# A change to a kernel

A Trainium2 kernel in raw Bass. Each change is traced through the code before it is run; then its result is given, and at the end why.

## The inputs

From the reference program:

~~~python
D_MODEL = 1024
BATCH = 1
SEQ = 512
DEPTH = 1
MIX_WIDTH = D_MODEL
ATT_WIDTH = MIX_WIDTH // 2
RWKV_WIDTH = MIX_WIDTH - ATT_WIDTH
HD_ATT = 64
H_ATT = ATT_WIDTH // HD_ATT
HD_RWKV = 64
H_RWKV = RWKV_WIDTH // HD_RWKV
Q_LORA = 256
KV_LATENT = 128
IDX_HEADS = 8
IDX_DIM = 64
TOPK_MAX = 256
Q_BLOCK = 128
NUM_BUCKETS = 32
MAX_DISTANCE = 128
DECAY_LORA = 64
AAA_LORA = 64
GATE_LORA = 160
GN_EPS = 64e-5
ATT_COLS = Q_LORA + KV_LATENT + IDX_DIM + IDX_HEADS
RWKV_COLS = 3 * RWKV_WIDTH + DECAY_LORA + AAA_LORA + GATE_LORA
IN_COLS = ATT_COLS + RWKV_COLS
D_FF = -(-8 * D_MODEL // 768) * 256
NORM_EPS = 1e-6
DEPTH_2 = 2
CHUNK = 64
RMS_EPS = 1e-6
D_FF_2 = 2816
POOL_WINDOWS = (2, 4, 8, 16)
POOL_GROUP = D_MODEL // 8
POOL_WIDTH = POOL_GROUP * len(POOL_WINDOWS)
FOX_HEADS = 8
FOX_HEAD_DIM = D_MODEL // (2 * FOX_HEADS)
FOX_WIDTH = FOX_HEADS * FOX_HEAD_DIM
AB_IN = POOL_WIDTH + 3 * FOX_WIDTH + FOX_HEADS
AB_MIX = POOL_WIDTH + FOX_WIDTH
MLA_HEADS = 16
MLA_V = 64
def setup_inputs(seed=0):
    out = dict(first_inputs(seed))
    for name, value in second_inputs(seed + 1).items():
        if name != "x":
            out[name + "_2"] = value
    return out
def setup_inputs(seed=0):
    import zlib
    import numpy as np
    out = dict(_drawn_inputs(seed))
    spreads = {}
    factors = {'mix_post_norm': 2.98,
     'ffn_post_norm': 3.696,
     'q_norm': 4.289,
     'kv_norm': 4.446,
     'idx_k_norm': 4.831,
     'w_decay_up': 8.0,
     'a0': 3.581,
     'k_k': 8.0,
     'k_a': 3.007,
     'ln_x_gain': 4.314,
     'ln_x_bias': 8.0,
     'mla_q_norm_2': 8.0,
     'mla_kv_norm_2': 8.0}
    for name, (base, spread) in spreads.items():
        noise = np.random.default_rng([zlib.crc32(name.encode()), seed]).standard_normal(out[name].shape)
        drawn = base * np.exp(spread * noise) if base else spread * noise
        out[name] = __import__('jax').numpy.asarray(drawn.astype(out[name].dtype))
    for name, factor in factors.items():
        out[name] = (out[name] * factor).astype(out[name].dtype)
    return out
~~~

## The kernel

This version passes the check below. Parts that the changes do not touch are left out, as marked.

~~~python
import math
from collections import namedtuple
from contextlib import ExitStack
import numpy as np
import concourse.bass as bass
from concourse import mybir
F32 = mybir.dt.float32
F32R = mybir.dt.float32r
I32 = mybir.dt.int32
ALU = mybir.AluOpType
ACT = mybir.ActivationFunctionType
AX = mybir.AxisListType
P = 128
T = 512
D = 1024
KD = D // P
# ... lines 17 to 46 left out
def columns(rows, base):
    at, out = base, {}
    for name, n in rows:
        out[name] = at
        at += n
    return out, at
COL, _end = columns(ROWS_A, 0)
_colb, PAR_W = columns(ROWS_B, P)
# ... lines 55 to 99 left out
        self.bank = [ctx.enter_context(nc.psum_tensor(f"bank{i}", [P, 512], F32)) for i in range(8)]
        self.loaded = [sem(f"chunk_loaded{i}") for i in range(RING)]
        self.tiles_done, self.high_done, self.low_done = sem("tiles_done"), sem("high_done"), sem("low_done")
# ... lines 103 to 128 left out
class SumOfSquares:
    def __init__(self, K, st, tag, src, dst, bank):
        self.K, self.src, self.dst, self.bank = K, src, dst, bank
        self.s_sq, self.s_add, self.s_sum = st.sems(f"{tag}_squared", f"{tag}_added", f"{tag}_summed")
    def square(self, k):
        self.K.nc.scalar.activation(self.dst[k], self.src[k], ACT.Square).then_inc(self.s_sq, 1)
# ... lines 135 to 143 left out
    def columns(self, pe):
        K, d = self.K, self.dst
        if len(d) > 2:
            pe.wait_ge(self.s_add, 1)
        pe.wait_ge(self.s_sq, len(d))
        for b in range(TB):
            last = product(pe, K.bank[self.bank][:, b:b + 1],
                           [(x[:, b * P:(b + 1) * P], K.k("ones")[:, 0:1]) for x in ([d[0], d[-1]] if len(d) > 1 else [d[0]])])
        last.then_inc(self.s_sum, 1)
    def preload(self):
        K = self.K
        K.nc.scalar.activation(K.warm[:, :], K.k("eps")[:, 0:1], ACT.Sqrt)
class Rstd:
    def __init__(self, K, st, tag, bank, out, width, sums=None):
        self.K, self.bank, self.out, self.width, self.sums = K, bank, out, width, sums
        self.col = st.sb(f"{tag}_root", [P, TB])
        self.value = K.bank[out][:, :]
        self.s_root, self.s_inv, self.s_out = st.sems(f"{tag}_root", f"{tag}_inverse", f"{tag}_spread")
    def root(self, act):
        K = self.K
        if self.sums:
            act.wait_ge(self.sums.s_sum, 1)
        K.nc.scalar.activation(self.col[:, :], K.bank[self.bank][:, 0:TB], ACT.Sqrt, bias=K.k("eps")[:, 0:1],
                               scale=1.0 / self.width).then_inc(self.s_root, 1)
    def invert(self, dve):
        dve.wait_ge(self.s_root, 1)
        self.K.nc.vector.reciprocal(self.col[:, :], self.col[:, :]).then_inc(self.s_inv, 1)
    def spread(self, pe):
        K = self.K
        pe.wait_ge(self.s_inv, 1)
        for b in range(TB):
            last = pe.matmul(K.bank[self.out][:, b * P:(b + 1) * P], self.col[:, b:b + 1].broadcast_to([P, P]), K.k("ident"),
                             start=True, stop=True)
        last.then_inc(self.s_out, 1)
# ... lines 178 to 181 left out
    def __init__(self, K, st, gain, exact=False):
        self.K, self.gain, self.exact = K, gain, exact
        self.s_sq, self.s_hh = st.sems("next_squared", "next_high")
    def scalar(self, k):
        K = self.K
# ... lines 187 to 191 left out
        K = self.K
# ... lines 193 to 196 left out
        K = self.K
# ... lines 198 to 201 left out
class PostNorm:
    def __init__(self, K, st, coef, acc):
        self.K, self.coef, self.acc = K, coef, acc
# ... lines 205 to 207 left out
    def squares(self, act):
        K = self.K
        for m in range(2):
            K.nc.scalar.activation(self.sq[:, m, :], K.h[:, KD - 2 + m, :], ACT.Square).then_inc(self.s_sq, 1)
# ... lines 212 to 220 left out
        K = self.K
# ... lines 222 to 229 left out
    def root(self, act):
        K = self.K
        act.wait_ge(self.s_sum, 1)
        K.nc.scalar.activation(self.col[:, :], K.bank[6][:, 0:TB], ACT.Sqrt, bias=K.k("eps")[:, 0:1], scale=1.0 / D).then_inc(self.s_root, 1)
# ... lines 234 to 237 left out
        K, v = self.K, self.K.nc.vector
# ... lines 239 to 243 left out
class Split:
    def __init__(self, K, st, first, norm=None, defer=None, post=None):
        self.K, self.nc, self.norm, self.defer = K, K.nc, norm, defer
# ... lines 247 to 253 left out
        if norm:
            self.s_h, = st.sems("normed")
            self.value, K.norm_value = K.norm_value, None
            if self.value is None:
                self.rstd = Rstd(K, st, "norm", K.sum_bank, 7, D)
# ... lines 259 to 266 left out
    def high(self, act, name, r, words=SLOT):
        K, s = self.K, self.K.plan.segments[name]
# ... lines 269 to 272 left out
        if n == self.pieces:
            for j in range(4):
                part = slice(j * words // 4, (j + 1) * words // 4)
                last = self.nc.scalar.copy(self.wh[:, n % 2, part], K.ring[:, n % RING, part]).then_inc(self.s_wh, 1)
            act.drain().then_inc(K.high_done, 1)
        else:
            self.nc.scalar.copy(self.wh[:, n % 2, 0:words], K.ring[:, n % RING, 0:words]).then_inc(K.high_done, 1)
    def low(self, dve, name, r, words=SLOT):
        K, s = self.K, self.K.plan.segments[name]
# ... lines 282 to 294 left out
        K, s = self.K, self.K.plan.segments[name]
# ... lines 296 to 300 left out
    def squares(self, act):
        if self.post:
            self.post.squares(act)
        if self.norm and self.rstd:
            self.rstd.root(act)
    def sums(self, pe):
        if self.post:
            self.post.sums(pe)
        if self.norm and self.rstd:
            self.rstd.spread(pe)
    def invert(self, dve):
        if self.post:
            self.post.add(dve)
        if self.norm and self.rstd:
            self.rstd.invert(dve)
    def features_scalar(self, act):
        K = self.K
        if self.norm:
            for k in range(KD):
                act.wait_ge(self.s_h, k + 1)
                self.nc.scalar.copy(self.hh[:, k, :], K.h[:, k, :]).then_inc(self.s_hh, 1)
# ... lines 322 to 333 left out
        K, v = self.K, self.nc.vector
# ... lines 335 to 354 left out
        K = self.K
        pe.wait_ge(self.s_add, 1)
        pe.matmul(K.bank[7][:, :], K.k("ones"), K.h[:, 0, :], start=True, stop=True).then_inc(self.s_sum, 1)
    def deferred_root(self, act):
        K = self.K
        if self.defer:
            act.wait_ge(self.s_sum, 1)
            K.nc.scalar.activation(K.rs[:, :], K.bank[7][:, :], ACT.Sqrt, bias=K.k("eps")[:, 0:1], scale=1.0 / D).then_inc(self.s_root, 1)
    def deferred_inverse(self, dve):
        K = self.K
# ... lines 365 to 368 left out
    def normed_vector(self, dve):
        K, v = self.K, self.nc.vector
        gain, shift = self.norm
# ... lines 372 to 384 left out
    def features_vector(self, dve, src, first_low):
        self.first_low = first_low
        if self.norm:
# ... lines 388 to 399 left out
        K = self.K
# ... lines 401 to 412 left out
    def feature(self, pe, k, wait, cols=slice(0, T)):
# ... lines 414 to 451 left out
    st = ExitStack()
# ... lines 453 to 462 left out
    st.sem = sem
    st.sb = lambda n, shape, dt=F32: st.enter_context(nc.sbuf_tensor(f"{name}_{n}", shape, dt))
    st.sems = lambda *ns: [sem(n) for n in ns]
# ... lines 466 to 476 left out
        return [(dst[:, 0:32], mu[0:1, 1792:1824])]
    if name == "idx_k_norm":
        return [(dst[:, 0:64], io[name]), (dst[:, 64:128], io[name])]
    if name == "ab_b_forget_2":
        return [(dst[:, 0:8], io[name])]
    ap = io[name]
    if name == "norm_ffn_2":
        return [(dst, ap.rearrange("a b (n p) -> (a b n) p", p=P))]
    if name == "r_k":
        return [(dst, ap.rearrange("a (n h) d -> (a n) (h d)", h=2))]
    if len(ap.shape) == 1:
        return [(dst, ap.rearrange("(n p) -> n p", p=P))]
    return [(dst, ap.rearrange("a (n p) -> (a n) p", p=P))]
class Modulation:
    def __init__(self, K, st, name, first):
        self.K, self.nc, self.name, self.first = K, K.nc, name, first
        self.seg = K.plan.segments[name]
        self.row = st.sb("row", [P, 2, WC])
        self.zero = st.sb("mod_zero", [P, WC])
        self.s_silu, self.s_row, self.s_turned, self.s_clear = st.sems("silu_c", "row_out", "row_turned", "mod_cleared")
    def tensor(self, pe, between=None):
        K, count = self.K, self.seg["count"]
        pe.wait_ge(self.s_clear, 1)
        for b in (6, 7):
            pe.matmul(K.bank[b][:, 0:WC], self.zero[:, 0:P], self.zero[:, :], start=True, stop=True)
        if self.first == 0:
            pe.wait_ge(self.s_silu, 1)
        def turn(r):
            pe.wait_ge(self.s_row, r + 1)
            for m in range(2):
                at = self.first + 2 * r + m
                last = pe.matmul(K.bank[5][:, at:at + 1], self.row[:, r % 2, m * P:(m + 1) * P], K.k("ones")[:, 0:1], start=True, stop=True)
            last.then_inc(self.s_turned, 1)
        for r in range(count):
            n = self.seg["n0"] + r
            pe.wait_ge(K.loaded[n % RING], 16 * (n // RING + 1))
            w = K.ring[:, n % RING, :].rearrange("p (k n) -> p k n", n=WC)
            for half in range(2):
                for g in range(4):
                    k = 4 * half + g
                    last = pe.matmul(K.bank[6 + r % 2][32 * g:32 * g + 1, 0:WC], K.coef[:, k:k + 1], w[:, k, :],
                                     start=half == 0, stop=half == 1)
            last.then_inc(K.tiles_done, 1)
            if r > 0:
                turn(r - 1)
            if between and r in between:
                between[r]()
        turn(count - 1)
    def silu(self):
        K = self.K
        self.nc.scalar.activation(K.coef[:, 0:8], K.par[:, COL["c"]:COL["c"] + 8], ACT.Silu).then_inc(self.s_silu, 1)
    def clear(self):
        self.nc.vector.memset(self.zero[:, :], 0.0).then_inc(self.s_clear, 1)
    def row_out(self, act, r):
        K = self.K
        act.wait_ge(K.tiles_done, self.seg["mark0"] + r + 1)
        self.nc.scalar.activation(self.row[:, r % 2, :], K.bank[6 + r % 2][:, 0:WC], ACT.Copy).then_inc(self.s_row, 1)
    def scalar(self, act):
        for r in range(self.seg["count"]):
            self.row_out(act, r)
    def vector(self, dve):
        K, v, mod, coef = self.K, self.nc.vector, self.K.mod, self.K.coef
        par = lambda name: K.par[:, COL[name]:COL[name] + KD]
        dve.wait_ge(self.s_turned, self.seg["count"])
        a, b = self.first, self.first + 2 * self.seg["count"]
        v.tensor_tensor(mod[:, a:b], K.bank[5][:, a:b], K.par[:, a:b], ALU.add)
        dve.drain()
        if self.first == 0:
            v.scalar_tensor_tensor(coef[:, 8:16], mod[:, 8:16], 1.0, par("mix_pre_norm"), ALU.add, ALU.mult)
        elif b == 48:
            v.tensor_tensor(coef[:, 16:24], mod[:, 16:24], par("mix_post_norm"), ALU.mult)
            v.scalar_tensor_tensor(coef[:, 24:32], mod[:, 32:40], 1.0, par("ffn_pre_norm"), ALU.add, ALU.mult)
            v.tensor_tensor(coef[:, 32:40], mod[:, 40:48], par("ffn_post_norm"), ALU.mult)
def start_stage(K):
    nc, io = K.nc, K.io
    with stage(K, "start") as st:
        rows = st.sb("rows", [P, 2, P])
        xin = st.sb("xin", [P, TB, D])
        s_ident, s_x, s_zero, s_a, s_b, s_par, s_xt, s_xv, s_xa = st.sems(
            "ident", "x_in", "zero", "rows_a_turned", "rows_b_turned", "par", "x_turned", "x_vector", "x_scalar")
# ... lines 557 to 563 stand in the diff
            at = n = 0
            for name, cnt in group:
                for dst, src in param_rows(io, name, cnt, rows, which, at):
                    e.dma_start(dst, src).then_inc(s_rows[which], 16)
                    n += 1
                at += cnt
            n_rows[which] = n
        with nc.Block() as block:
            @block.sync
            def _(sp):
                sp.dma_start(K.const[:, 0:early], io["const"][:, 0:early]).then_inc(s_ident, 16)
                K.stream(sp, RING)
                for t in range(TB):
                    sp.dma_start(xin[:, t, :], io["x"][0, t * P:(t + 1) * P, :]).then_inc(s_x, 16)
                rows_in(sp, 1, ROWS_B)
                K.stream(sp, K.plan.end("mod1") + RING)
                sp.dma_start(K.const[:, early:CONST_W], io["const"][:, early:CONST_W]).then_inc(K.const_in, 16)
            @block.scalar
            def _(act):
# ... lines 583 to 599 stand in the diff
                M.clear()
                dve.wait_ge(s_a, 1)
                nc.vector.tensor_copy(K.par[:, 0:N_A], K.bank[0][:, 0:N_A]).then_inc(s_par, 1)
                for k in range(0, KD, 2):
                    dve.wait_ge(s_xt, k + 1)
                    nc.vector.tensor_copy(K.x[:, k, :], K.bank[k % 4][:, :]).then_inc(s_xv, 1)
                dve.wait_ge(s_b, 1)
                nc.vector.tensor_copy(K.par[:, P:P + N_B], K.bank[0][:, 0:N_B])
                R.invert(dve)
                M.vector(dve)
            @block.gpsimd
            def _(pool):
                nxt.add(pool, nc.gpsimd)
            @block.tensor
            def _(pe):
                def turn_x(ks):
                    pe.wait_ge(s_x, 16 * TB)
                    for k in ks:
                        if k >= 4:
                            pe.wait_ge(s_xa if k % 2 else s_xv, k // 2 - 1)
                        for t in range(TB):
                            last = pe.transpose(K.bank[k % 4][:, t * P:(t + 1) * P], xin[:, t, k * P:(k + 1) * P], K.k("ident"))
                        last.then_inc(s_xt, 1)
                def turn_b():
                    pe.wait_ge(s_rows[1], 16 * n_rows[1])
                    pe.wait_ge(s_xv, 4)
                    pe.transpose(K.bank[0][:, 0:N_B], rows[0:N_B, 1, :], K.k("ident")[0:N_B, 0:N_B]).then_inc(s_b, 1)
                pe.wait_ge(s_ident, 16)
# ... lines 628 to 635 stand in the diff
    with stage(K, name) as st:
        sq = st.sb("sq", [P, sum(len(job[0]) for job in jobs), T])
        s_w, = st.sems("written")
        sums, rstds, at = [], [], 0
        for j, (tiles, width, _) in enumerate(jobs):
            sums.append(SumOfSquares(K, st, f"job{j}", tiles, [sq[:, at + i, :] for i in range(len(tiles))], j))
            rstds.append(Rstd(K, st, f"job{j}", j, 7 - j, width, sums[-1]))
            at += len(tiles)
        nxt = SumOfSquares(K, st, "next", tiles_of(K.x), tiles_of(K.h), 3) if carry else None
        fut = Ahead(K, st, ahead) if ahead else None
        with nc.Block() as block:
            @block.sync
            def _(sp):
                if loads:
                    loads(sp)
            @block.scalar
            def _(act):
                for s in sums:
                    for i in range(len(s.src)):
                        s.square(i)
                for r in rstds:
                    r.root(act)
                if carry:
                    for k in range(KD):
                        act.wait_ge(s_w, k + 1)
                        nxt.square(k)
                    nxt.preload()
                if fut:
                    for k in range(fut.DONE):
                        act.wait_ge(s_w, k + 1)
                        fut.scalar(k)
            @block.gpsimd
            def _(pool):
                if carry:
                    nxt.add(pool, nc.gpsimd)
                if fut:
                    fut.add(pool)
            @block.tensor
            def _(pe):
                for s in sums:
                    s.columns(pe)
                for r in rstds:
                    r.spread(pe)
                if carry:
                    nxt.columns(pe)
            @block.vector
            def _(dve):
                for s in sums:
                    s.add(dve, nc.vector)
                for r in rstds:
                    r.invert(dve)
                for r, (tiles, _, write) in zip(rstds, jobs):
                    dve.wait_ge(r.s_out, 1)
                    for i in range(len(tiles)):
                        write(i, r.value, dve).then_inc(s_w, 1)
                        if fut and i >= 2:
                            fut.vector(dve, i - 2)
        if carry:
            K.sum_bank = nxt.bank
def residual_norm(K, name, coef, ahead=None):
    v = K.nc.vector
    def write(i, rstd, dve):
        v.scalar_tensor_tensor(K.h[:, i, :], K.h[:, i, :], coef(i), rstd, ALU.mult, ALU.mult)
        dve.drain()
        return v.tensor_tensor(K.x[:, i, :], K.x[:, i, :], K.h[:, i, :], ALU.add)
    norm_stage(K, name, [(tiles_of(K.h), D, write)], carry=ahead is None, ahead=ahead)
def small_job(K, tiles, gains, width):
    return tiles, width, lambda i, rstd, dve: K.nc.vector.scalar_tensor_tensor(
        tiles[i], tiles[i], gains[i], rstd, ALU.mult, ALU.mult)
THIRDS = (4, 4, 3)
def ffn_chunk(g, u, d, c):
    t, r = divmod(c, 12)
    ups = 2 * THIRDS[t]
    if r < ups:
        return (g, u)[r % 2][:, :, (r // 2) * WC + 4 * WC * t:(r // 2 + 1) * WC + 4 * WC * t]
    return d[:, 8 * t:8 * t + ups, (r - ups) * WC:(r - ups + 1) * WC]
def ffn_stage(K, name, residual, norm=None, defer=None, ahead=None, exact=False, post=None, sums=None):
    nc, plan = K.nc, K.plan
    with stage(K, name) as st:
        S = Split(K, st, name, norm, defer, post)
# ... lines 716 to 719 left out
        nxt = Ahead(K, st, ahead, exact) if ahead else None
# ... lines 721 to 723 left out
        with nc.Block() as block:
# ... lines 725 to 759 left out
            def _(act):
                S.squares(act)
                S.high(act, name, 0)
                S.features_scalar(act)
                for t, c0, i0, steps in thirds:
                    for r in range(2 * steps + 4):
# ... lines 766 to 783 left out
                        if t == 2 and nxt and 2 * steps <= r < 2 * steps + 3:
                            for m in range(2):
                                k = 2 * (r - 2 * steps) + m
                                act.wait_ge(s_free, 16 + k + 1)
                                nxt.scalar(k)
# ... lines 789 to 793 left out
                if nxt or sums:
                    K.nc.scalar.activation(K.warm[:, :], K.k("eps")[:, 0:1], ACT.Sqrt)
            @block.vector
            def _(dve):
# ... lines 798 to 800 left out
                for t, c0, i0, steps in thirds:
                    for r in range(2 * steps + 4):
# ... lines 803 to 809 left out
                        if r >= 2 * steps:
                            d = r - 2 * steps
                            if t == 2 and nxt and d:
                                for m in range(2):
                                    nxt.vector(dve, 2 * d - 2 + m)
# ... lines 815 to 843 left out
            def _(pool):
# ... lines 845 to 852 left out
                if nxt:
                    nxt.add(pool)
# ... lines 855 to 859 left out
def linear_stage(K, name, tiles, banks=8, scalar=lambda t: t % 2 == 1, extra=None, src=None, norm=None, defer=None, ahead=None):
# ... lines 861 to 864 left out
    with stage(K, name) as st:
        S = Split(K, st, tiles[0][0], norm, defer)
        s_v, s_s = st.sems("vector_out", "scalar_out")
        nxt = Ahead(K, st, ahead) if ahead else None
# ... lines 869 to 878 left out
        with nc.Block() as block:
# ... lines 880 to 898 left out
            def evacuate(e, side, split):
                for n, (seg, j, words, members) in enumerate(chunks):
# ... lines 901 to 905 left out
                    for t in members:
                        at("at_scalar" if side else "at_vector", t)
                        if nxt and not side and t:
                            nxt.vector(e, t - 1)
# ... lines 910 to 914 left out
                        elif nxt:
                            e.wait_ge(s_v, t + 1)
                            nxt.scalar(t)
# ... lines 918 to 920 left out
            def _(act):
                S.squares(act)
# ... lines 923 to 925 left out
                if nxt:
# ... lines 927 to 939 left out
            def _(pool):
# ... lines 941 to 943 left out
                if nxt:
                    nxt.add(pool)
def copier(nc, dst, scale=None):
    def go(bank, engine):
        if engine == "scalar":
            return nc.scalar.copy(dst, bank) if scale is None else nc.scalar.activation(dst, bank, ACT.Copy, scale=scale)
        return nc.vector.tensor_copy(dst, bank) if scale is None else nc.vector.tensor_scalar(dst, bank, scale, None, ALU.mult)
    return go
def scaled(K, dst, scale=None):
# ... lines 953 to 963 left out
def out_stage(K, name, y, residual, ahead=None):
# ... lines 965 to 971 left out
        linear_stage(K, name, tiles, banks=7, scalar=lambda t: False, src=y, ahead=ahead)
    else:
        linear_stage(K, name, tiles, src=y)
def finish_stage(K, gain):
    nc = K.nc
    with stage(K, "finish") as st:
        out, col = st.sb("out", [P, TB, D]), st.sb("col", [P, TB])
# ... lines 979 to 983 left out
        with nc.Block() as block:
            @block.scalar
            def _(act):
# ... lines 987 to 989 left out
                nc.scalar.activation(col[:, :], K.bank[7][:, 0:TB], ACT.Sqrt, bias=K.k("eps")[:, 0:1], scale=1.0 / D).then_inc(s_root, 1)
# ... lines 991 to 1013 left out
            def _(pe):
                def turn(n, ks):
                    half, t = pieces[n]
                    for k in ks:
# ... lines 1018 to 1040 left out
def in_proj_stage(K, M, norm):
# ... lines 1042 to 1068 left out
    def tensor(pe):
        pe.wait_ge(box["w"], 48)
        product(pe, K.bank[6][:, :], [(box["wik"][:, k, :], K.h[:, k, :]) for k in range(KD)]).then_inc(box["side"], 1)
        for b in range(TB):
            last = product(pe, K.bank[7][:, 8 * b:8 * b + 8],
                           [(K.h[:, k, b * P:(b + 1) * P], box["wiw"][:, k, :]) for k in range(KD)])
        last.then_inc(box["side"], 1)
# ... lines 1076 to 1096 left out
    linear_stage(K, "inproj", tiles, banks=6, scalar=lambda t: False,
                 extra={"sems": sems, "box": box, "sync": sync, "tensor": tensor, "before": before, "helper": helper, "vector": vector}, norm=norm)
# ... lines 1099 to 1108 left out
def dsa_prep_stage(K, A, M):
    nc, io = K.nc, K.io
    with stage(K, "dsaprep") as st:
# ... lines 1112 to 1122 left out
        put([(K.bank[0][0:8, :], rb[:, :], bucket[:, 0:512])], lambda: nc.scalar.copy(rev[:, 0:512], K.bank[0][0:8, :]))
# ... lines 1124 to 1126 left out
        put([(K.bank[2][:, n * P:(n + 1) * P], wuk[:, n * P:(n + 1) * P], None) for n in range(4)],
            lambda: nc.scalar.copy(wukt[:, :, :].rearrange("p a b -> p (a b)"), K.bank[2][:, :]))
        n_ukt = len(steps)
        put([(K.bank[3][:, b * P:(b + 1) * P], M.ckv[:, b * P:(b + 1) * P], None) for b in range(4)],
            lambda: nc.scalar.copy(A.ckvt[:, :, :].rearrange("p a b -> p (a b)"), K.bank[3][:, :]))
        for n in range(4):
            b = (4 + n) % 8
            put([(K.bank[b][:, :], wuq[:, k, n * P:(n + 1) * P], M.cq[:, k, :]) for k in range(2)],
                lambda n=n, b=b: nc.scalar.copy(q[:, n, :], K.bank[b][:, :]))
        n_q = len(steps)
        for n in range(4):
            put([(K.bank[n][:, :], wiq[:, k, n * P:(n + 1) * P], M.cq[:, k, :]) for k in range(2)],
                lambda n=n: nc.scalar.copy(A.iq[:, n, :], K.bank[n][:, :]))
# ... lines 1140 to 1144 left out
        for h in range(8):
            b = (4 + h) % 8
            put([(K.bank[b][:, :], K.k("flip"), shifted[:, h, :])],
                lambda h=h, b=b: nc.scalar.copy(A.bias[:, h, :], K.bank[b][:, :]))
# ... lines 1149 to 1246 left out
def attention_stage(K, name, H, rows, q, k, v, vw, dest, bias=None, prep=None, decay=None):
# ... lines 1248 to 1251 left out
    with stage(K, name) as st:
        S = st.sb("S", [P, 6, T])
# ... lines 1254 to 1260 left out
        with nc.Block() as block:
# ... lines 1262 to 1340 left out
            def _(act):
                for j in range(NP + 3):
# ... lines 1343 to 1349 left out
                    if 2 <= j <= NP + 1:
                        for m in (2 * j - 4, 2 * j - 3):
# ... lines 1352 to 1355 left out
                            nc.scalar.copy(pt[:, m % 4, 0:w], K.bank[4 + m % 2][:, 0:w]).then_inc(s_pt, 1)
                    if j >= 3:
                        g = j - 3
                        h, i = items[2 * g]
                        if shared:
                            act.wait_ge(s_pv, g + 1)
                            nc.scalar.copy(dest(h, i), K.bank[6 + g % 2][:, 0:P]).then_inc(s_out, 1)
                        else:
                            for m in (2 * g, 2 * g + 1):
                                h, i = items[m]
                                act.wait_ge(s_pv, m + 1)
                                nc.scalar.copy(dest(h, i), K.bank[6 + m % 2][:, 0:P]).then_inc(s_out, 1)
# ... lines 1368 to 1384 left out
def mixer1(K, norm):
    nc = K.nc
    with ExitStack() as st:
        sb = lambda n, shape: st.enter_context(nc.sbuf_tensor(n, shape, F32))
        M = Bag()
        y = sb("y", [P, KD, T])
        M.cq, M.ckv, M.ik, M.iw = sb("cq", [P, 2, T]), sb("ckv", [P, T]), sb("ik", [P, T]), sb("iw", [P, 32])
        with ExitStack() as rs:
            rb = lambda n, shape: rs.enter_context(nc.sbuf_tensor(n, shape, F32))
            M.rkv, M.wa, M.g, M.g2 = rb("rkv", [P, 12, T]), rb("wa", [P, T]), rb("g", [P, T]), rb("g2", [32, T])
            in_proj_stage(K, M, norm)
# ... lines 1396 to 1423 left out
def rwkv_prep_stage(K, M, R, rnd):
    nc, io = K.nc, K.io
    ps = (2 * rnd, 2 * rnd + 1)
    W = R.W
    with stage(K, f"rprep{rnd}") as st:
        root, oka = st.sb("root", [P, 2, 8]), st.sb("oka", [P, 2])
        s_w, s_lora, s_dots, s_sig, s_kk, s_sq, s_norm, s_root, s_inv, s_spread, s_l, s_exp, s_keys = st.sems(
            "w", "lora", "dots", "sigmoid", "kk", "square", "norm", "root", "inverse", "spread", "logs", "exp", "keys")
        key = lambda e: M.rkv[:, 4 + ps[e], :]
        with nc.Block() as block:
            @block.sync
            def _(sp):
                if rnd == 0:
                    sp.dma_start(R.wl[0:64, :], io["w_decay_up"][0]).then_inc(s_w, 16)
                    sp.dma_start(R.wl[64:128, :], io["w_aaa_up"][0]).then_inc(s_w, 16)
            @block.tensor
            def _(pe):
# ... lines 1441 to 1443 left out
                for e, p in enumerate(ps):
                    pe.matmul(K.bank[4 * e][:, :], R.wl[0:64, p * P:(p + 1) * P], M.wa[0:64, :], start=True, stop=True).then_inc(s_dots, 1)
                    pe.matmul(K.bank[4 * e + 1][:, :], R.wl[64:128, p * P:(p + 1) * P], M.wa[64:128, :], start=True, stop=True).then_inc(s_dots, 1)
# ... lines 1447 to 1491 left out
            def _(dve):
# ... lines 1493 to 1523 left out
                for e, p in enumerate(ps):
# ... lines 1525 to 1529 left out
                    v.tensor_copy(R.end[:, e, :], chunks(W[e].X)[:, :, C - 1])
def rwkv_chunk_stage(K, M, R, rnd, y):
# ... lines 1532 to 1534 left out
    with stage(K, f"rchunk{rnd}") as st:
        S = st.sb("state", [P, 2, 2, HD])
# ... lines 1537 to 1539 left out
        def group_steps(g):
            W, b0 = R.W[g], 4 * g
# ... lines 1542 to 1562 left out
            for src, dst in ((V, W.vt), (W.KH, W.kht), (W.BH, W.bht), (W.A, W.at)):
                extra.append((g, full(src, None, 3), [("act", lambda dst=dst: a.copy(dst, bank(3)))]))
# ... lines 1565 to 1567 left out
            extra.append((g, full(W.akt, W.vt, 3), [("act", lambda: a.copy(W.akt, bank(3)))]))
# ... lines 1569 to 1581 left out
            put(full(W.TT, W.at, 0), [("act", lambda: a.copy(W.X, bank(0)))])
            put(full(W.TT, W.akt, 1), [("act", lambda: a.copy(W.T, bank(1)))])
            put(full(W.X, W.bht, 2), [("dve", lambda: v.tensor_tensor(W.nt, bank(2), W.A, ALU.add))])
            put(full(W.X, W.rb, 3), [("dve", lambda: v.tensor_tensor(W.RT, bank(3), W.RT, ALU.add))])
            put(full(W.bht, W.T, 0, (W.kht, W.vt)), [("act", lambda: a.copy(W.at, bank(0)))])
            put(full(W.T, W.rb, 1, (W.vt, W.rk)), [("act", lambda: a.copy(W.akt, bank(1)))])
# ... lines 1588 to 1595 left out
        with nc.Block() as block:
# ... lines 1597 to 1600 left out
            def _(pe):
# ... lines 1602 to 1613 left out
                for c in range(1, NCH):
                    cc = slice(c * C, (c + 1) * C)
                    for e in range(2):
                        W, b0 = R.W[e], 4 * e
# ... lines 1618 to 1628 left out
            def _(pool):
                pool.wait_ge(s_pe, n_A)
                for e in range(2):
                    nc.gpsimd.tensor_tensor(chunks(R.W[e].A), wide("eye"), R.end[:, e, :].unsqueeze(2).broadcast_to([P, NCH, C]),
                                            ALU.mult).then_inc(s_diag, 1)
            @block.vector
            def _(dve):
# ... lines 1636 to 1647 left out
                for e in range(2):
                    v.tensor_copy(S[:, e, 0, :], zz(R.W[e])[:, 0:C]).then_inc(s_sv, 1)
                for c in range(1, NCH - 1):
                    for e in range(2):
                        dve.wait_ge(s_sp, 2 * (c - 1) + e + 1)
                        v.tensor_tensor(S[:, e, c % 2, :], K.bank[4 * e + c % 2][:, 0:HD], zz(R.W[e])[:, c * C:(c + 1) * C], ALU.add).then_inc(s_sv, 1)
                for e, p in enumerate(ps):
                    dve.wait_ge(s_sp, 2 * (NCH - 2) + e + 1)
                    v.tensor_copy(y[:, 4 + p, 0:C], yy(R.W[e])[:, 0:C])
                    v.tensor_tensor(y[:, 4 + p, C:T], K.bank[4 * e + 2][:, C:T], yy(R.W[e])[:, C:T], ALU.add)
# ... lines 1658 to 1665 left out
def rwkv_finish_stage(K, M, y):
    nc, io = K.nc, K.io
    with stage(K, "rfin") as st:
# ... lines 1669 to 1672 left out
        s_w, s_mean, s_yc, s_sq, s_var, s_root, s_rk, s_bonus, s_done = st.sems(
            "w", "mean", "centred", "square", "var", "root", "rk", "bonus", "done")
# ... lines 1675 to 1724 left out
def rwkv(K, M, y):
    nc = K.nc
    with ExitStack() as st:
        sb = lambda n, shape: st.enter_context(nc.sbuf_tensor(n, shape, F32))
        R = Bag()
        with ExitStack() as inner:
            isb = lambda n, shape: inner.enter_context(nc.sbuf_tensor(n, shape, F32))
            R.wl, R.end = isb("wl", [P, 512]), isb("end", [P, 2, NCH])
            spare = isb("spare", [P, 22, T])
            room = [spare[:, n, :] for n in range(22)] + [K.h[:, n, :] for n in range(KD)] + [y[:, n, :] for n in range(4)]
            R.W = [Operands(*room[0:17]), Operands(*room[17:34])]
            for rnd in range(2):
                rwkv_prep_stage(K, M, R, rnd)
                rwkv_chunk_stage(K, M, R, rnd, y)
        rwkv_finish_stage(K, M, y)
PAD = 16
def ab_in_stage(K, B, gain, y):
# ... lines 1742 to 1796 left out
        S = box["split"]
# ... lines 1798 to 1810 left out
    def token_root():
        act.wait_ge(box["w"], 16)
        act.copy(box["hi"][:, :, :], wf[:, :, :]).then_inc(box["wh"], 1)
        act.wait_ge(box["sum"], 1)
        act.activation(box["col"][:, :], K.bank[7][:, 0:TB], ACT.Sqrt, bias=K.k("eps")[:, 0:1], scale=1.0 / D).then_inc(box["root"], 1)
# ... lines 1816 to 1891 left out
def mla_in_stage(K, B, gain):
# ... lines 1893 to 1897 left out
    R = slice(64, 96)
# ... lines 1899 to 1911 left out
        S = box["split"]
# ... lines 1913 to 1915 left out
    def rope_high():
        nc.scalar.wait_ge(box["w"], 64)
        nc.scalar.copy(box["hi"][:, :, :], box["wr"][:, :, :]).then_inc(box["wh"], 1)
# ... lines 1919 to 1937 left out
    def scalar(act):
# ... lines 1939 to 1942 left out
        nc.scalar.copy(box["turn"][R, :], K.bank[5][96:128, :]).then_inc(box["other"], 1)
    def vector(dve):
# ... lines 1945 to 1951 left out
        nc.vector.tensor_tensor(B.kr[R, :], K.bank[5][R, :], B.cos[R, :], ALU.mult)
        nc.vector.tensor_tensor(box["turn"][R, :], box["turn"][R, :], B.sin[R, :], ALU.mult)
        dve.drain()
        nc.vector.tensor_tensor(B.kr[R, :], B.kr[R, :], box["turn"][R, :], ALU.add)
        dve.drain()
        nc.vector.tensor_tensor(B.kr[R, :], B.kr[R, :], K.rs[R, :], ALU.mult)
# ... lines 1958 to 1966 left out
def mla_prep_stage(K, B):
    nc, io = K.nc, K.io
    R = slice(64, 96)
    swap = K.h
    with stage(K, "mlaprep") as st:
# ... lines 1972 to 1982 left out
        with nc.Block() as block:
# ... lines 1984 to 2002 left out
            wide = lambda ap: ap[R, :].unsqueeze(1).broadcast_to([ROPE, 4, T])
            turned = lambda g: (B.Q[R, 4 * g:4 * g + 4, :], swap[R, 4 * (g % 2):4 * (g % 2) + 4, :])
# ... lines 2005 to 2024 left out
            def _(act):
                nc.scalar.copy(B.K[R, :, :], B.kr[R, :].unsqueeze(1).broadcast_to([ROPE, MH, T]))
# ... lines 2027 to 2045 left out
        B.Q, B.K = isb("mQ", [QK, MH, T]), isb("mK", [QK, MH, T])
# ... lines 2047 to 2092 left out
        K = Core(nc, ctx, io, plan)
# ... lines 2094 to 2160 left out
def kernel(**inputs):
# ... lines 2162 to 2169 left out
    io["out"] = nc.dram_tensor("out", (1, T, D), F32, kind="ExternalOutput").ap()
# ... lines 2171 to 2173 left out
~~~

## The check

Each version is built for the chip and then run in the instruction-level simulator with its race detector on. The run must end, and the outputs must be finite and agree with the reference within bounds. A version can fail by a data race, a semaphore race, a deadlock, NaN or inf, wrong values, a read of memory that it has not written, or a refusal by the build. The simulator fills memory that was never written with NaN and refuses most reads of bytes that still belong to an earlier tile. The race detector takes semaphore waits and drains, with what follows from them, as order. Queue order serves between TensorE's matmuls and transposes, except in the row-tile case below; on another engine it does not order a compute instruction's write after an earlier compute instruction's read, whatever the distance. It also counts as data races, when nothing orders them, two engines on one PSUM bank and 32-partition quadrant, reads included; two matmuls from different row tiles of one tiling mode into one bank and quadrant; and two Pool instructions in which different Q7 cores both read or both write the same 16 partitions, the cores being counted from each operand's start partition. A wait on an engine's compute instruction covers its earlier compute instructions. Most reads of SBUF or PSUM bytes last written under another tensor's name are refused, padding included.

## Change 1, to the kernel above

~~~diff
--- before.py
+++ after.py
@@ -557,7 +557,7 @@
         s_rows, n_rows = st.sems("rows_a", "rows_b"), [0, 0]
         M = Modulation(K, st, "mod1", 0)
         nxt = SumOfSquares(K, st, "next", tiles_of(K.x), tiles_of(K.h), 4)
-        R = Rstd(K, st, "norm", 4, 7, D, nxt)
+        R = Rstd(K, st, "norm", 4, 6, D, nxt)
         early = CONST["freq"][1]
         def rows_in(e, which, group):
             e.wait_ge(s_zero, 1)
@@ -583,17 +583,26 @@
                 rows_in(act, 0, ROWS_A)
                 act.wait_ge(s_par, 1)
                 M.silu()
+                def copies(ks):
+                    for k in ks:
+                        act.wait_ge(s_xt, k + 1)
+                        nc.scalar.copy(K.x[:, k, :], K.bank[k % 4][:, :]).then_inc(s_xa, 1)
+                def squares(ks):
+                    for k in ks:
+                        act.wait_ge(s_xa if k % 2 else s_xv, k // 2 + 1)
+                        nxt.square(k)
                 for r in range(4):
                     M.row_out(act, r)
-                for k in range(1, KD, 2):
-                    act.wait_ge(s_xt, k + 1)
-                    nc.scalar.copy(K.x[:, k, :], K.bank[k % 4][:, :]).then_inc(s_xa, 1)
-                for k in range(KD):
-                    act.wait_ge(s_xa if k % 2 else s_xv, k // 2 + 1)
-                    nxt.square(k)
-                for r in range(4, 8):
-                    M.row_out(act, r)
+                copies((1, 3))
+                squares(range(4))
+                M.row_out(act, 4)
+                copies((5, 7))
+                squares((4, 5))
+                M.row_out(act, 5)
+                squares((6, 7))
+                M.row_out(act, 6)
                 R.root(act)
+                M.row_out(act, 7)
             @block.vector
             def _(dve):
                 nc.vector.memset(rows[:, :, :], 0.0).then_inc(s_zero, 1)
@@ -628,8 +637,7 @@
                 pe.wait_ge(s_rows[0], 16 * n_rows[0])
                 pe.transpose(K.bank[0][:, 0:N_A], rows[0:N_A, 0, :], K.k("ident")[0:N_A, 0:N_A]).then_inc(s_a, 1)
                 pe.wait_ge(s_par, 1)
-                M.tensor(pe, {3: lambda: turn_x(range(4)), 4: lambda: turn_x(range(4, 8)), 5: turn_b, 7: lambda: nxt.columns(pe)})
-                R.spread(pe)
+                M.tensor(pe, {3: lambda: turn_x(range(4)), 4: lambda: turn_x(range(4, 8)), 5: turn_b, 6: lambda: nxt.columns(pe), 7: lambda: R.spread(pe)})
         K.norm_value = R.value
 def norm_stage(K, name, jobs, carry=False, loads=None, ahead=None):
     nc = K.nc
~~~

### Trace

1. The diff, hunk by hunk.
- Hunk 1: `R.out` moves from bank 7 to bank 6, so `R.spread` writes `bank[6][:, 0:512]` and `K.norm_value` names bank 6.
- Hunk 2: the ScalarE order becomes rows 0-3, copies 1 and 3, squares 0-3, row 4, copies 5 and 7, squares 4 and 5, row 5, squares 6 and 7, row 6, `R.root`, row 7. It touches, among others, `s_xt`, `s_xa`, `s_xv`, `s_sq`, `s_row`, `tiles_done`, `s_sum`, `s_root`, banks 1, 3, 4, 6, 7, `K.x`, `K.h`, `R.col` and the `row` buffer.
- Hunk 3: `nxt.columns` moves from `between[7]` to `between[6]`, and `R.spread` moves from after `turn(count - 1)` to `between[7]`. It touches, among others, banks 4, 5, 6, `s_add`, `s_sq`, `s_sum`, `s_inv`, `s_out`, `K.h` and `R.col`.

2. Trip count. ScalarE runs `row_out` for r = 0..7 in both versions and `between` has key 7, so count = 8. The TensorE order is: mm0; mm1, turn0; mm2, turn1; mm3, turn2, `turn_x(0..3)`; mm4, turn3, `turn_x(4..7)`; mm5, turn4, `turn_b`; mm6, turn5, columns; mm7, turn6, spread; turn7. Trip r writes `bank[6 + r % 2]`, so even trips use bank 6 and odd trips use bank 7.

3. Is there a cycle in the middle trips?
- `turn_x(0..3)` waits only on `s_x` and raises `s_xt` to 4. Copies 1 and 3 need `s_xt` >= 2 and >= 4 and take `s_xa` to 2. VectorE copies 0 and 2 take `s_xv` to 2.
- Squares 0..3 wait `s_xv`>=1, `s_xa`>=1, `s_xv`>=2 and `s_xa`>=2, all supplied by those copies.
- Row 4 waits for mm4, which follows `turn_x(0..3)` with only a ring wait in between.
- `turn_x(4..7)` waits `k // 2 - 1`: `s_xv`>=1, `s_xa`>=1, `s_xv`>=2, `s_xa`>=2. None depends on row 4.
- Copies 5 and 7 need `s_xt` 6 and 8. Those come after turn3, which needs `s_row`>=4, already met.
- Row 5 needs mm5. turn4 needs row 4, issued earlier. `turn_b` needs `s_xv`>=4 and the rows DMA.
No wait here points forward into an instruction that depends on it.

4. Is there a cycle in the last trips?
- mm6, then turn5 needs `s_row`>=6 (row 5).
- `columns` needs `s_add`>=1 and `s_sq`>=8. Squares 6 and 7 follow row 5 and need `s_xv`>=4 and `s_xa`>=4, both met. The body of `add` is left out.
- Row 6 needs mm6, which precedes columns. `R.root` needs `s_sum`, raised by columns.
- mm7, then turn6 needs `s_row`>=7 (row 6, ahead of root).
- spread needs `s_inv`. `R.invert` follows the `s_b` copy on VectorE and waits for `s_root`.
- Row 7 needs mm7 only. turn7 needs row 7, and `M.vector` needs `s_turned`>=8.
The chain ends on every engine.

5. Semaphore meaning. Each of `s_xa`, `s_sq` and `s_row` is still raised by ScalarE alone and in the same index order: copies 1, 3, 5, 7; squares 0..7; rows 0..7. Every count names the same instruction as before, and no increment was added or dropped.

6. Spread into bank 6 against the last reader of bank 6. Row 6 reads `bank[6][:, 0:WC]` on all 128 partitions. TensorE runs `turn(6)` with `pe.wait_ge(self.s_row, r + 1)`, that is `s_row`>=7, before `between[7]`. `pe.wait_ge(self.s_inv, 1)` also follows from root, which comes after row 6 on ScalarE. Row 7 reads bank 7, a different bank, so it may overlap the spread. In the new position bank 7 would have collided with row 7, and hunk 1 avoids that.

7. Spread against mm6 on TensorE. mm6 uses `K.coef[:, k:k + 1]` with a 128-row contraction and column tiles at 32g. The spread also contracts 128 rows, so no row tile differs. In addition mm6 is ordered by `tiles_done` to row 6 and by `s_row` back to TensorE. The Trainium skill, PSUM — Partial Sum Buffer, states that a `first_mm` matmul clears written-bits, not data, over the bank in its quadrants. Each spread matmul has `start=True, stop=True` on its own 128 columns, so all 512 columns are overwritten and nothing accumulates. After the spread only turn7 runs, and it writes bank 5.

8. Bank 6 and bank 7 reuse by the modulation matmuls. mm(r) overwrites the bank that row r-2 read. turn(r-2) runs in trip r-1 and waits `s_row`>=r-1, which is row r-2. For r=6, turn4 covers row 4. For r=7, turn5 covers row 5. This holds under the new order.

9. The `row` buffer. Row r overwrites slot r % 2, which turn(r-2) read. Row r waits `tiles_done` from mm(r), issued after turn(r-2). The Trainium skill, TensorE: Matmul & The Clock Gate, states that matmuls start and end in program order, so that increment covers the read. For row 7, turn5 precedes mm7.

10. Banks 1, 3 and 4.
- The transposes for k=5 and 7 wait `s_xa`>=1 and >=2 before they overwrite banks 1 and 3.
- Bank 4 is written by columns and read by root after `s_sum`. No other printed access to bank 4 exists in the stage.
- ScalarE reads banks 1 and 3 while VectorE reads banks 0 and 2.
- Squares read `K.x[k]` after a wait on the copy's own semaphore, and write `K.h[k]` once each.
- `R.col` runs root, invert, spread through `s_root` and `s_inv`.
These accesses are each ordered by a printed wait.

11. The consumer of `K.norm_value`. `Split.__init__` takes it as `self.value` in `in_proj_stage`. There `linear_stage` runs with `banks=6`, and the side work writes `K.bank[6][:, :]` and `K.bank[7][:, 8 * b:8 * b + 8]`. Can the side write reach bank 6 while `normed_vector` still reads it?
- The printed wait is only `box["w"]`>=48.
- The product reads `K.h[:, k, :]` for k = 0..7, the normed features (`features_scalar` waits `s_h`>=k+1 before reading them). It can only run correctly after VectorE has produced them.
- In the passing version the bank 7 product starts with k=0 and overwrites the same norm value, directly after the bank 6 product, with no printed wait between them.
- If the waits were per k inside `product`, its first matmul would hit bank 6 early. The pairs printed carry only operands and no wait, so the order on `K.h` must be established before `tensor(pe)` is entered, for all eight k. That implies every read of the norm value has finished.
The body of `normed_vector` and the call site of `tensor` are left out.

12. Forecast. No deadlock, semaphore ambiguity or unordered bank access follows from the printed lines. The riskiest new access inside the stage is the spread into bank 6, closed by `pe.wait_ge(self.s_row, r + 1)` in turn6 and by `pe.wait_ge(self.s_inv, 1)`. The remaining risk is the bank 6 write in `in_proj_stage`, whose ordering lines are unseen. The version is expected to pass.

Verdict before the run: it passes the check (chance of passing: 88 in 100).

### Result

The version passed the check. It also gave the right result on a Trainium2 chip.

## Why change 1 passed

A near version failed with a data race:

~~~text
PsumBankConflict: PSUM bank conflict (core 0): Activation READ(bank7) and the earlier PE WRITE(bank7) both use PSUM bank 7, partitions 0-31, and nothing orders them: the earlier instruction is PE instruction #126 and engine Activation is only synchronized with PE instructions through #120.
Prior Instruction I-353 :  PE Matmult out=[dt.float32@bank7_set+384:[[512, 128], [1, 128]]] in=[dt.float32@const_set:[[2694, 128], [1, 128]], dt.float32@start_norm_root_set+3:[[4, 128], [0, 128]]] start_tensor_calc=True stop_tensor_calc=True tile_size=(128, 128) tile_position=(0, 0)  update:S[start_norm_spread]++1
[cut]
~~~

From that version to this one:

~~~diff
--- before.py
+++ after.py
@@ -558,5 +558,5 @@
         M = Modulation(K, st, "mod1", 0)
         nxt = SumOfSquares(K, st, "next", tiles_of(K.x), tiles_of(K.h), 4)
-        R = Rstd(K, st, "norm", 4, 7, D, nxt)
+        R = Rstd(K, st, "norm", 4, 6, D, nxt)
         early = CONST["freq"][1]
         def rows_in(e, which, group):
~~~

The risky place is `R.spread`, moved to `between[7]`. Trip r writes `K.bank[6 + r % 2]`, so at that point bank 7 holds the row of trip 7, and `M.row_out(act, 7)` waits only on `K.tiles_done`. Before the change, bank 7 was safe because the spread followed `turn(count - 1)`, which waits for `s_row` >= 8.

The near version kept bank 7. Its message names the last spread matmul, I-353, at `bank7_set+384` (b = 3, 3 × 128), which raises `start_norm_spread`. ScalarE is synchronized only through #120. The two matmuls of `turn(6)` and the four of the spread lead from #120 to #126, so #120 is the last matmul of trip 7, which raises `tiles_done`. The one ScalarE read of bank 7 in the stage that waits on that matmul is row 7, so row 7 is the reader.

The rule comes from the message, and the Trainium skill, PSUM — Partial Sum Buffer, agrees: two engines must not touch one bank and quadrant unordered. The near version on a chip: not run.

`Rstd(K, st, "norm", 4, 6, D, nxt)` sends the spread to bank 6. The last ScalarE reader of that bank is row 6. `pe.wait_ge(self.s_row, r + 1)` in `turn(6)`, value 7, comes before the spread and orders it after that read. No later matmul of the stage writes bank 6.

The trace in hindsight. Step 6 decided the case: it closed the spread into bank 6 with `s_row` >= 7 and stated that bank 7 would collide with row 7, which matches the near version's conflict. Step 4 rested on the left-out body of `add`. Step 11 rested on the left-out `normed_vector`, `product` and the call site of `tensor`, and it inferred their order from the bank 7 product of the passing version instead of a printed wait. The race detector's pass settles that the write to `K.bank[6][:, :]` in `in_proj_stage` is ordered after the reads of the norm value, and the chip run gave the right result.

To carry over. When a matmul is moved earlier, into a loop that alternates between two PSUM banks, list the waits it no longer follows and find which bank still has an unread result at that trip. Aim it at the bank whose last reader a wait already passed covers, then check the later users of that bank.
